# A change to a kernel

A Trainium2 kernel in raw Bass. Each change is traced through the code before it is run; then its result is given, and at the end why.

## The inputs

From the reference program:

~~~python
D_MODEL = 1024
BATCH = 1
SEQ = 256
DEPTH = 2
N_MIXERS = 2
N_RET_LAYERS = (DEPTH + 1) // 2
N_CONV_LAYERS = DEPTH // 2
RET_HEADS = D_MODEL // 256
RET_QK_DIM = D_MODEL // RET_HEADS
RET_V_DIM = 2 * D_MODEL // RET_HEADS
RET_CHUNK = 128
ROPE_BASE = 10000.0
CONV_WIDTH = 31
FF_DIM = 7 * D_MODEL // 2
N_EXPERTS = 8
TOP_K = 2
EPS = 1e-6
kernel_name = "hybrid_retention_conformer_moe"
_drawn_inputs = setup_inputs
def setup_inputs(seed: int = 0) -> dict:
    key = jax.random.key(seed)
    ks = jax.random.split(key, 20)
    f32 = jnp.float32
    D, F, E = D_MODEL, FF_DIM, N_EXPERTS
    ret_in = 2 * RET_HEADS * RET_QK_DIM + 2 * RET_HEADS * RET_V_DIM
    ret_v = RET_HEADS * RET_V_DIM
    def nrm(k, shape, fan_in):
        return jax.random.normal(k, shape, f32) * (fan_in ** -0.5)
    def gain(k, shape):
        return 1.0 + 0.02 * jax.random.normal(k, shape, f32)
    def bias(k, shape):
        return 0.02 * jax.random.normal(k, shape, f32)
    return {
        "x": jax.random.normal(ks[0], (BATCH, SEQ, D), f32),
        "positions": jnp.broadcast_to(jnp.arange(SEQ, dtype=jnp.int32)[None, :], (BATCH, SEQ)),
        "norm_mix_g": gain(ks[1], (DEPTH, D)),
        "norm_ffn_g": gain(ks[2], (DEPTH, D)),
        "final_norm_g": gain(ks[3], (D,)),
        "ret_w_in": nrm(ks[4], (N_RET_LAYERS, D, ret_in), D),
        "ret_w_out": nrm(ks[5], (N_RET_LAYERS, ret_v, D), ret_v),
        "conv_w_pw1": nrm(ks[6], (N_CONV_LAYERS, D, 2 * D), D),
        "conv_b_pw1": bias(ks[7], (N_CONV_LAYERS, 2 * D)),
        "conv_w_dw": nrm(ks[8], (N_CONV_LAYERS, CONV_WIDTH, D), CONV_WIDTH),
        "conv_b_dw": bias(ks[9], (N_CONV_LAYERS, D)),
        "conv_ln_g": gain(ks[10], (N_CONV_LAYERS, D)),
        "conv_ln_b": bias(ks[11], (N_CONV_LAYERS, D)),
        "conv_w_pw2": nrm(ks[12], (N_CONV_LAYERS, D, D), D),
        "conv_b_pw2": bias(ks[13], (N_CONV_LAYERS, D)),
        "ffn_w_gu": nrm(ks[14], (N_RET_LAYERS, D, 2 * F), D),
        "ffn_w_down": nrm(ks[15], (N_RET_LAYERS, F, D), F),
        "moe_w_router": nrm(ks[16], (N_CONV_LAYERS, D, E), D),
        "moe_w_gu": nrm(ks[17], (N_CONV_LAYERS, E, D, 2 * F), D),
        "moe_w_down": nrm(ks[18], (N_CONV_LAYERS, E, F, D), F),
    }
def setup_inputs(seed=0):
    import zlib
    import numpy as np
    out = dict(_drawn_inputs(seed))
    spreads = {}
    factors = {'final_norm_g': 9.07,
     'conv_b_pw1': 3.942,
     'conv_ln_g': 2.844,
     'conv_ln_b': 6.661,
     'conv_b_pw2': 4.827}
    for name, (base, spread) in spreads.items():
        noise = np.random.default_rng([zlib.crc32(name.encode()), seed]).standard_normal(out[name].shape)
        drawn = base * np.exp(spread * noise) if base else spread * noise
        out[name] = __import__('jax').numpy.asarray(drawn.astype(out[name].dtype))
    for name, factor in factors.items():
        out[name] = (out[name] * factor).astype(out[name].dtype)
    return out
~~~

## The kernel

This version passes the check below. Parts that the changes do not touch are left out, as marked.

~~~python
import numpy as np
import concourse.bass as bass
from concourse import mybir
from contextlib import ExitStack
SEQ, D, P = 256, 1024, 128
TILES = SEQ // P
HEADS, DQK, DV = 4, 256, 512
FF, NE = 3584, 8
TAPS = 31
EPS = 1e-6
BANK = 512
DC = D // P
RAW, SPLIT = 6, 3
BLK = 2048
STEPS = FF // BANK
STEP_BLOCKS = 6
B_OUT = 2 * (6 * D // BANK)
B_FFN = B_OUT + 2 * D // 256
B_PW1 = B_FFN + STEPS * STEP_BLOCKS
# ... lines 20 to 30 stand in the diff
S_MAIN = STEPS + SOLO * STEPS
MIXED = 8
ROUND = STEPS + 2
def trunk(nc, x, positions, norm_mix_g, norm_ffn_g, final_norm_g, ret_w_in, ret_w_out, conv_w_pw1,
          conv_b_pw1, conv_w_dw, conv_b_dw, conv_ln_g, conv_ln_b, conv_w_pw2, conv_b_pw2, ffn_w_gu,
          ffn_w_down, moe_w_router, moe_w_gu, moe_w_down, c_mats, c_freq, c_decay, c_route, out):
# ... lines 37 to 39 left out
    with ctx:
        ctx.enter_context(nc.allow_non_contiguous_dma(reason="small vectors"))
        cursor = [(nc.sbuf_base + 63) // 64 * 64]
        def at(name, shape, dt, where=None):
            size = int(np.prod(shape[1:])) * 4
            off = cursor[0] if where is None else where
            if where is None:
                cursor[0] += (size + 63) // 64 * 64
            assert off + size <= nc.sbuf_usable_end, (name, off + size)
            return nc.alloc_sbuf_tensor_at(name, shape, dt, offset=off)
# ... lines 50 to 53 left out
        z_at = cursor[0]
        z = at("z", [P, TILES, D], f32)
        xt_at = cursor[0]
        xx = at("xx", [P, DC, TILES, 2 * P], f32r)
        xh, xl, xmix = xx[:, :, :, 0:P], xx[:, :, :, P:2 * P], xx[:, :, :, HALF:HALF + P]
        gains_at = cursor[0]
        gains = at("gains", [P, 2, D], f32)
        mats = at("mats", [P, 6, P], f32)
        ident, earlier, ones, iota, fold, share = (mats[:, i, :] for i in range(6))
        small = at("small", [48, P], f32)
        smallT = at("smallT", [P, 48], f32)
# ... lines 65 to 70 stand in the diff
        mhalf = at("mhalf", [P, 8], f32)
        stage_at = cursor[0]
        o_at = stage_at
        one_row = at("one_row", [1, P], f32, o_at)
        qk = at("qk", [P, 2, TILES, D], f32, o_at)
        o = at("o", [P, HEADS, TILES, DV], f32, o_at)
        qT = at("qT", [P, 2 * HEADS, SEQ], f32, xt_at)
        kT = at("kT", [P, 2 * HEADS, SEQ], f32, xt_at + 8192)
        oTl = at("oTl", [P, 16, SEQ], f32r, xt_at)
        v_at = o_at + 16384
        v = at("v", [P, HEADS, TILES, DV], f32, v_at)
        oTh = at("oTh", [P, 16, SEQ], f32r, v_at)
# ... lines 83 to 87 left out
        S = at("S", [P, 2, 384], f32, r_at + 8192)
# ... lines 89 to 95 left out
        hT = at("hT", [P, 4, TILES, 2 * P], f32r, stage_at)
        hTh, hTl, hTmix = hT[:, :, :, 0:P], hT[:, :, :, P:2 * P], hT[:, :, :, HALF:HALF + P]
        sgate = at("sgate", [P, TILES, BANK], f32, stage_at + 8192)
        hid = at("hid", [P, TILES, BANK], f32, stage_at + 12288)
        gate_in, up_in = sgate[:, 0, :], hid[:, 0, :]
        gateT = sgate[:, 1, 0:2 * P].rearrange("p (c n) -> p c n", c=4)
        hidT = hid[:, 1, 0:2 * P].rearrange("p (c n) -> p c n", c=4)
# ... lines 103 to 114 stand in the diff
        hT32 = at("hT32", [P, DC, SEQ], f32, conv_at + 16384)
        m_at = conv_at + 24576
        yh = at("yh", [P, 2, D], f32r, m_at)
        yl = at("yl", [P, 2, D], f32r, m_at + 8192)
        spare = [at("spare0", [P, BLK], f32, m_at), at("spare1", [P, BLK], f32, conv_at + 8192),
                 at("spare2", [P, BLK], f32, m_at + 8192), at("spare3", [P, BLK], f32, conv_at + 16384)]
        ring = raw + spare
        onehot = at("onehot", [P, TILES, 2 * P], f32r, m_at + 16384)
        onehotT = at("onehotT", [P, 2, SEQ], f32r, m_at + 18432)
        identr = at("identr", [P, P], f32r, m_at + 20480)
        wr = at("wr", [P, DC, NE], f32, m_at + 20992)
# ... lines 126 to 130 left out
        lgT = at("lgT", [NE, SEQ], f32, m_at + 21632)
# ... lines 132 to 139 left out
        z_rows = nc.dram_tensor("z_rows", (SEQ + 1, D), f32, kind="Internal").ap()
        table = nc.dram_tensor("slot_table", (2 * NE * P, 1), f32, kind="Internal").ap()
        by_slot = table.rearrange("(p n) o -> p (n o)", p=P)
        xg = at("xg", [P, 4, D], f32, conv_at)
# ... lines 144 to 148 left out
        both = at("both", [P, TILES], f32, m_at + 21760)
# ... lines 150 to 165 left out
        bank = [ctx.enter_context(nc.psum_tensor(f"bank{i}", [P, BANK], f32)) for i in range(8)]
        def sem(name):
            return ctx.enter_context(nc.semaphore(name))
# ... lines 169 to 172 left out
        pe_done = sem("pe_done")
        whi_read = sem("whi_read")
        L = {n: sem(f"ld_{n}") for n in ("x0", "x1", "pos", "gain0", "gain1", "gain2", "gain3", "gain4", "mats", "ident",
# ... lines 176 to 182 left out
        z_done = sem("z_done")
# ... lines 184 to 205 left out
        hid_done = sem("hid_done")
        hT_ps = sem("hT_ps")
        hTh_done = sem("hTh_done")
        hTl_done = sem("hTl_done")
        small_ps = sem("small_ps")
# ... lines 211 to 217 stand in the diff
        pad_set = sem("pad_set")
        y_done = sem("y_done")
        mu_ps = sem("mu_ps")
        yc_done = sem("yc_done")
        sq_done = sem("sq_done")
# ... lines 223 to 290 left out
        scat_ps = sem("scat_ps")
        dve_seq = sem("dve_seq")
        act_seq = sem("act_seq")
        out_done = sem("out_done")
        QKT = [6, 7, 0, 1, 2, 3, 4, 5]
# ... lines 296 to 306 stand in the diff
        SCAT_LAST = [bank[0], bank[2], bank[4], bank[5]]
        SIDE_BANKS = [bank[1], bank[3]]
        SIDE_DOWN = [[bank[6], bank[7]], [bank[1], bank[3]]]
        SCAT_SIDE = [bank[6], bank[7], bank[1], bank[3]]
        SIDE_ROWS = [b[:, :].rearrange("p (c t n) -> p c t n", c=2, t=2) for b in SCAT_SIDE]
# ... lines 312 to 319 left out
        def landings(block, six=0):
            place = home(block, six)
            split_in_two = sum(home(b) == place for b in range(B_PW1, min(B_PW2, block + 1)))
            if isinstance(six, int) and block < B_MOE + MOE_BLOCKS:
                return sum(home(b) == place for b in range(block + 1)) + split_in_two
            count = block // RAW + 1 + split_in_two
            if block >= B_MOE:
                first = range(B_MOE, B_MOE + MOE_BLOCKS)
                count += sum(home(b) == place for b in first) - sum(b % RAW == place for b in first)
# ... lines 329 to 331 left out
        def steps_of(part):
            each = (STEPS - 1) // PARTS
            return range(part * each, (part + 1) * each)
# ... lines 335 to 351 left out
        def _(sp):
            for t in range(TILES):
                sp.dma_start(res[:, t, :], x[0, t * P:(t + 1) * P, :]).then_inc(L[f"x{t}"], 16)
# ... lines 355 to 372 left out
            for n in range(12):
                for half in range(2):
                    load(2 * n + half, cols(ret_w_in[0], half, n * BANK))
                if n == 0:
                    sp.dma_start(posi[:, :], positions[0].rearrange("(t p) -> p t", p=P)).then_inc(L["pos"], 16)
                    sp.dma_start(freq[:, :], c_freq.partition_broadcast(P)).then_inc(L["freq"], 16)
                    for i, w in enumerate((conv_b_dw, conv_ln_g, conv_ln_b)):
                        sp.dma_start(small[i * DC:(i + 1) * DC, :], w[0].rearrange("(c p) -> c p", p=P)).then_inc(L["small"], 16)
                    sp.dma_start(small[3 * DC:5 * DC, :], conv_b_pw1[0].rearrange("(c p) -> c p", p=P)).then_inc(L["small"], 16)
                    sp.dma_start(small[5 * DC:6 * DC, :], norm_ffn_g[1].rearrange("(c p) -> c p", p=P)).then_inc(L["small"], 16)
                    sp.dma_start(wdw[:, :, :], conv_w_dw[0].rearrange("k (c p) -> (k c) p", p=P)
                                 .rearrange("(a r) p -> r a p", a=2)).then_inc(L["wdw"], 16)
# ... lines 385 to 463 left out
            for t in range(TILES):
                for h in range(2):
                    sp.wait_ge(z_done, 16 + 2 * t + h + 1)
                    cols = slice(h * BANK, (h + 1) * BANK)
# ... lines 468 to 470 left out
        def _(pool):
# ... lines 472 to 479 left out
            root(0)
            for h in range(HEADS):
                pool.wait_ge(gr_var, h + 1)
                nc.gpsimd.tensor_tensor(gr[:, 1, 2 * h:2 * h + 2], gr[:, 0, 2 * h:2 * h + 2], mhalf[:, 0:2],
                                        ALU.pow).then_inc(gr_rstd, 1)
# ... lines 485 to 490 stand in the diff
            nc.gpsimd.memset(rk[:, 5, 0, :], 0.0).then_inc(moe_set, 1)
            nc.gpsimd.memset(fill[:, :], float(SEQ)).then_inc(fill_set, 1)
            nc.gpsimd.memset(tot[:, 0:1], 0.0).then_inc(yh_done, 2)
            nc.gpsimd.memset(tot[:, 1:2], 0.0).then_inc(yl_done, 2)
            nc.gpsimd.memset(tot[:, 2:3], 0.0).then_inc(scat_ps, 2)
# ... lines 496 to 499 left out
            def build_onehot(dst, place):
                for h in range(2):
                    for n in range(2 * TILES):
                        at_ = n % 2 * P + h * HALF
                        last = nc.gpsimd.tensor_scalar(dst[:, n // 2, at_:at_ + HALF], iota[:, h * HALF:(h + 1) * HALF],
# ... lines 505 to 507 left out
            def own(ins):
                seq[0] += 1
                ins.then_inc(pool_seq, 1)
                pool.wait_ge(pool_seq, seq[0])
            pool.wait_ge(fill_set, 1)
            nc.gpsimd.dma_start(by_slot, fill[:, :]).then_inc(table_set, 16)
            nc.gpsimd.dma_start(z_rows[SEQ:SEQ + 1, :].rearrange("o (a n) -> (o a) n", a=2),
# ... lines 515 to 553 left out
            for h in range(2):
                nc.gpsimd.dma_start(flat[1][h * HALF:(h + 1) * HALF, :], by_slot[0:HALF, :]).then_inc(table_read, 16)
# ... lines 556 to 584 left out
        def _(act):
            seq = [0]
            def own(ins):
                seq[0] += 1
                ins.then_inc(act_seq, 1)
                act.wait_ge(act_seq, seq[0])
            act.dma_start(mats[:, 0, :], c_mats[:, 0, :]).then_inc(L["ident"], 16)
            act.dma_start(gains[0:1, 0, :], norm_mix_g[0:1, :]).then_inc(L["gain0"], 16)
            act.dma_start(mats[:, 1:6, :], c_mats[:, 1:6, :]).then_inc(L["mats"], 16)
            def squares(k, tiles=range(TILES)):
                for t in tiles:
                    if k == 0:
                        act.wait_ge(L[f"x{t}"], 16)
# ... lines 598 to 602 left out
            def hi(base, six=0):
                base, six = absolute(base, six)
                place = home(base, six)
                act.wait_ge(landed_in[place], 16 * landings(base, six) + 16 * six)
                if base >= SPLIT:
                    act.wait_ge(whi_read, base - SPLIT + 1 + 6 * six)
                    act.wait_ge(lo_done, base - SPLIT + 1 + 6 * six)
                nc.scalar.activation(whi[base % SPLIT][:, :], ring[place][:, :], ACT.Copy).then_inc(hi_done, 1)
            def xh_evac(k, tiles=range(TILES)):
                for t in tiles:
                    for q in range(2):
                        act.wait_ge(zT_done, 4 * k + 2 * t + q + 1)
                        nc.scalar.activation(xh[:, 4 * q:4 * q + 4, t, :],
                                             bank[2 * t + q][:, :].rearrange("p (c n) -> p c n", c=4),
                                             ACT.Copy).then_inc(xh_done, 1)
# ... lines 618 to 621 left out
            act.dma_start(gains[:, 1, :], norm_ffn_g[0].partition_broadcast(P)).then_inc(L["gain1"], 16)
            act.dma_start(decay[:, :, :], c_decay).then_inc(L["decay"], 16)
            hi(1)
            def vg(n):
                act.wait_ge(pe_done, 2 * n + 2)
# ... lines 627 to 632 left out
            for n in range(1, 12):
                hi(2 * n)
                hi(2 * n + 1)
                if n == 1:
                    act.wait_ge(small_ps, 1)
                    nc.scalar.activation(smallT[:, :], bank[4][:, 256:304], ACT.Copy).then_inc(small_sb, 1)
                    nc.scalar.activation(wdwT[:, :], bank[4][:, 0:248], ACT.Copy).then_inc(small_sb, 1)
# ... lines 640 to 647 left out
            for h in range(HEADS):
                act.wait_ge(qkT_done, 2 * h + 1)
                nc.scalar.activation(qT[:, 2 * h:2 * h + 2, :], bank[QKT[2 * h]][:, :].rearrange("p (c n) -> p c n", c=2),
                                     ACT.Copy).then_inc(qTc, 1)
            def gate(h):
                for t in range(TILES):
                    act.wait_ge(o_free, 2 * h + t + 1)
                    act.wait_ge(gr_rstd, h + 1)
                    nc.scalar.activation(o[:, h, t, :], o[:, h, t, :], ACT.Copy,
                                         scale=gr[:, 1, 2 * h + t:2 * h + t + 1]).then_inc(gated, 1)
            def oTh_evac(h):
                for t in range(TILES):
                    act.wait_ge(oT_ps, 2 * h + t + 1)
                    nc.scalar.activation(oTh[:, 4 * h:4 * h + 4, t * P:(t + 1) * P],
                                         bank[6 + t][:, :].rearrange("p (c n) -> p c n", c=4), ACT.Copy).then_inc(oTh_done, 1)
# ... lines 663 to 677 left out
            act.wait_ge(z_done, 4)
            act.dma_start(gains[:, 0, :], norm_mix_g[1].partition_broadcast(P)).then_inc(L["gain2"], 16)
# ... lines 680 to 683 left out
            act.dma_start(gains[:, 1, :], norm_ffn_g[1].partition_broadcast(P)).then_inc(L["gain3"], 16)
            def silu(s, before, tiles, scaled=False):
                act.wait_ge(pe_done, before)
# ... lines 687 to 695 left out
            def hTh_evac(s, tiles):
                act.wait_ge(hT_ps, 2 * s)
                for t in range(tiles):
                    last = nc.scalar.activation(hTh[:, :, t, :],
                                                bank[2 + t][:, :].rearrange("p (c n) -> p c n", c=4), ACT.Copy)
# ... lines 701 to 710 left out
            hi(B_FFN + 2)
            hi(B_FFN + 3)
            hi(B_FFN + 4)
            silu(None, B_FFN + 2, TILES, True)
            hi(B_FFN + 5)
            hTh_evac(1, TILES)
            hi(B_FFN + 6)
            hi(B_FFN + 7)
            hi(B_FFN + 8)
            silu(1, B_FFN + 6, TILES, True)
            hi(B_FFN + 9)
            with act.Fori(0, STEPS - 2) as i:
                step(B_FFN + 10, i + 2, i)
# ... lines 724 to 775 stand in the diff
                nc.scalar.activation(sq[:, c, :], y[:, c, :], ACT.Square).then_inc(sq_done, 1)
            for t in range(TILES):
                act.wait_ge(lnr_done, 1)
                nc.scalar.activation(diag[:, t, :], ident, ACT.Copy, scale=lnv[:, 1, t:t + 1]).then_inc(lnd_done, 1)
            for c in range(DC):
                act.wait_ge(yn_done, c + 1)
                own(nc.scalar.activation(y[:, c, :], y[:, c, :], ACT.Silu, bias=smallT[:, 2 * DC + c:2 * DC + c + 1],
                                         scale=smallT[:, DC + c:DC + c + 1]))
                nc.scalar.activation(xh[:, c, :, :], y[:, c, :].rearrange("p (t n) -> p t n", t=TILES), ACT.Copy).then_inc(vh_done, 1)
            hi(B_PW2 + 3)
            hi(B_MOE)
            hi(B_MOE + 1)
            for t in range(TILES):
# ... lines 789 to 791 left out
                nc.scalar.activation(hT32[:, 0:4, t * P:(t + 1) * P],
                                     bank[2 * t][:, :].rearrange("p (c n) -> p c n", c=4), ACT.Copy).then_inc(hT32_done, 1)
            squares(3, (1,))
            for t in range(TILES):
                act.wait_ge(lgT_ps, t + 1)
                nc.scalar.activation(lgT[:, t * P:(t + 1) * P], bank[4 + t][0:NE, 0:P], ACT.Copy).then_inc(lgT_done, 1)
            for t in range(TILES):
                act.wait_ge(z_done, 12 + 2 * t + 2)
                act.wait_ge(rstd_done, 6 + t + 1)
                nc.scalar.activation(z[:, t, :], z[:, t, :], ACT.Copy, scale=rstd[:, t:t + 1]).then_inc(zn_done, 1)
            hi(B_MOE + 2)
            nc.scalar.activation(identr[:, :], ident, ACT.Copy).then_inc(identr_done, 1)
            act.wait_ge(lg_max, 1)
            nc.scalar.activation(rk[:, 0, :, :], rk[:, 7, :, :], ACT.Exp).then_inc(ex_done, 1)
            nc.scalar.activation(warm[:, 0:1], smallT[:, 0:1], ACT.Silu)
# ... lines 807 to 809 left out
            def xh_gathered(e, banks=bank):
                for q in range(2):
                    act.wait_ge(gather_ps, 2 * e + q + 1)
                    nc.scalar.activation(xh[:, 4 * q:4 * q + 4, 0, :], banks[q][:, :].rearrange("p (c n) -> p c n", c=4),
                                         ACT.Copy).then_inc(xeh_done, 1)
# ... lines 815 to 820 left out
            def ohT_evac(e, tiles):
                act.wait_ge(ohT_ps, e + 1)
                nc.scalar.activation(onehotT[:, 0:tiles, :],
                                     bank[6][:, 0:tiles * SEQ].rearrange("p (s n) -> p s n", s=tiles),
                                     ACT.Copy).then_inc(ohT_done, 1)
            def y_hi(used):
                act.wait_ge(pe_done, used)
                for n in range(2):
                    nc.scalar.activation(yh[:, 0, n * BANK:(n + 1) * BANK], DOWN[0][n][:, :], ACT.Copy).then_inc(yh_done, 1)
            def y_hi2(used):
                act.wait_ge(pe_done, used)
# ... lines 832 to 860 left out
            def gate_out(s, before):
                act.wait_ge(pe_done, before)
                act.wait_ge(hid_done, 2 * s)
                act.wait_ge(hT_ps, 2 * s)
                nc.scalar.activation(gate_in, bank[0][:, :], ACT.Copy).then_inc(silu_done, 1)
            def up_out(before):
                act.wait_ge(pe_done, before)
                nc.scalar.activation(up_in, bank[2][:, :], ACT.Copy).then_inc(hid_done, 1)
# ... lines 869 to 872 left out
            def hidT_hi(s):
                act.wait_ge(hid_done, 2 * s)
                nc.scalar.activation(hT[:, :, 0, HALF:P], hidT, ACT.Copy).then_inc(hTh_done, 1)
# ... lines 876 to 901 left out
            def side_gates_out(before):
                act.wait_ge(pe_done, before)
                nc.scalar.activation(side_hid[:, 1, :], SIDE_BANKS[1][:, :], ACT.Copy).then_inc(gate1_out, 1)
# ... lines 905 to 914 left out
            def hidden_hi(s, kind):
                if kind == FEW:
                    act.wait_ge(hid_done, hids(s))
                    nc.scalar.activation(hT[:, :, 0, HALF:P], hidT, ACT.Copy).then_inc(hTh_done, 1)
                else:
                    hTh_evac(s, 1)
            def gates(s, before, kind):
                act.wait_ge(pe_done, before)
                act.wait_ge(hid_done, hids(s))
                if kind == FEW:
                    act.wait_ge(hT_ps, 2 * s)
                    nc.scalar.activation(gate_in, bank[0][:, :], ACT.Copy).then_inc(silu_done, 1)
                else:
                    nc.scalar.activation(sgate[:, 0, :], bank[0][:, :], ACT.Silu).then_inc(silu_done, 3)
            def ups(s, before, kind):
                if kind == FEW:
                    up_out(before)
                    act.wait_ge(hT_ps, 2 * s + 1)
                    nc.scalar.activation(gate_sum, halves_of(bank[0])[0], ACT.Copy).then_inc(silu_done, 1)
# ... lines 934 to 939 left out
            def turned(s, kind):
                if kind == FEW:
# ... lines 942 to 944 left out
                    nc.scalar.activation(up_sum, halves_of(bank[2])[0], ACT.Copy).then_inc(hid_done, 1)
# ... lines 946 to 986 left out
            def side_y_hi():
                act.wait_ge(side_done, 1)
                act.wait_ge(tile1_free, 2 * MAINS)
                for n in range(2):
                    nc.scalar.activation(yh[:, 0, n * BANK:(n + 1) * BANK], SIDE_DOWN[0][n][:, :], ACT.Copy).then_inc(yh_done, 1)
                nc.scalar.activation(yh[:, 1, :], acc[:, :], ACT.Copy).then_inc(side_yh_done, 1)
# ... lines 993 to 1001 left out
            def main_onehotT_out(i):
                act.wait_ge(ohT_ps, i + SOLO + 1)
                nc.scalar.activation(onehotT[:, 0, :], bank[3][:, 0:SEQ], ACT.Copy).then_inc(ohT_done, 1)
# ... lines 1005 to 1072 left out
            nc.scalar.activation(onehotT[:, 0, :], bank[5][:, 0:SEQ], ACT.Copy).then_inc(ohT_done, 1)
            act.wait_ge(side_ohT_ps, 1)
            nc.scalar.activation(side_onehotT[:, :, :], bank[4][:, :].rearrange("p (s n) -> p s n", s=2),
                                 ACT.Copy).then_inc(side_ohT_done, 1)
            act.wait_ge(side_gather_ps, 1)
            for q in range(4):
                for t, xb in enumerate((xb0, xb1)):
                    nc.scalar.activation(xb[:, 2 * q:2 * q + 2, 0:P], SIDE_ROWS[q][:, :, t, :],
                                         ACT.Copy).then_inc(side_xh_done, 1)
# ... lines 1082 to 1104 left out
            act.wait_ge(pe_done, B_MOE + MOE_BLOCKS * NE)
            for n in range(2):
                nc.scalar.activation(last_yh[:, n * BANK:(n + 1) * BANK], DOWN[0][n][:, :], ACT.Copy).then_inc(yh_done, 1)
            squares(4)
        @block.vector
        def _(dve):
            seq = [0]
            def own(ins):
                seq[0] += 1
                ins.then_inc(dve_seq, 1)
                dve.wait_ge(dve_seq, seq[0])
            def lo(base, six=0):
                base, six = absolute(base, six)
                dve.wait_ge(hi_done, base + 1 + 6 * six)
                if base >= SPLIT:
                    dve.wait_ge(pe_done, base - SPLIT + 1 + 6 * six)
# ... lines 1121 to 1125 left out
            def normalise(k, t, halves=(0, 1)):
                dve.wait_ge(L[f"gain{k}"], 16)
                dve.wait_ge(rstd_done, 2 * k + t + 1)
                for h in halves:
                    cols = slice(h * BANK, (h + 1) * BANK)
                    nc.vector.scalar_tensor_tensor(z[:, t, cols], res[:, t, cols], rstd[:, t:t + 1],
                                                   gains[:, k % 2, cols], ALU.mult, ALU.mult).then_inc(z_done, 1)
# ... lines 1133 to 1146 left out
            def normalise_first(t):
                dve.wait_ge(gain_ps, 1)
                dve.wait_ge(rstd_done, t + 1)
                for h in range(2):
                    cols = slice(h * BANK, (h + 1) * BANK)
                    nc.vector.scalar_tensor_tensor(z[:, t, cols], res[:, t, cols], rstd[:, t:t + 1],
                                                   bank[4 + h][:, :], ALU.mult, ALU.mult).then_inc(z_done, 1)
# ... lines 1154 to 1161 left out
            dve.wait_ge(L["pos"], 16)
            dve.wait_ge(L["freq"], 16)
# ... lines 1164 to 1182 left out
            def rope(n):
                dve.wait_ge(pe_done, 2 * n + 2)
# ... lines 1185 to 1213 left out
            dve.wait_ge(L["decay"], 16)
# ... lines 1215 to 1259 left out
            def residual(n, used, banks=DOWN):
                for t in range(TILES):
                    if t == 0:
                        dve.wait_ge(half_down, n)
                    else:
                        dve.wait_ge(pe_done, used)
# ... lines 1266 to 1279 left out
            def times_gain(k, t):
                dve.wait_ge(L[f"gain{k}"], 16)
                dve.wait_ge(res_done, 2 * k - 1 + t)
                for h in range(2):
                    cols = slice(h * BANK, (h + 1) * BANK)
                    nc.vector.tensor_tensor(z[:, t, cols], res[:, t, cols], gains[:, k % 2, cols], ALU.mult).then_inc(z_done, 1)
# ... lines 1286 to 1289 left out
            dve.wait_ge(pe_done, B_FFN)
# ... lines 1291 to 1296 left out
            def hidden_scaled(s, used):
                dve.wait_ge(pe_done, used)
# ... lines 1299 to 1303 left out
            def hidden(s, used, tiles):
                dve.wait_ge(pe_done, used)
# ... lines 1306 to 1322 left out
            def vl(c):
                dve.wait_ge(vh_done, c + 1)
                nc.vector.tensor_tensor(xl[:, c, :, :], y[:, c, :].rearrange("p (t n) -> p t n", t=TILES),
                                        xh[:, c, :, :].bitcast(f32), ALU.subtract).then_inc(vl_done, 1)
            for b in range(2, 6):
# ... lines 1328 to 1336 stand in the diff
            lo(B_PW1 - 2)
            hTl_evac(STEPS, TILES)
            lo(B_PW1 - 1)
            lo(B_PW1)
            residual(2, B_PW1)
            xl_evac(2)
            for b in range(1, 4):
                lo(B_PW1 + b)
            dve.wait_ge(small_sb, 2)
            dve.wait_ge(pad_set, 1)
            def glu(q):
# ... lines 1348 to 1355 stand in the diff
            def tap(c, k):
                if k:
                    dve.wait_ge(tap_seq, done[c])
                else:
                    dve.wait_ge(u_done, c + 1)
                w = wdwT[:, k * DC + c:k * DC + c + 1]
                if k == 0:
                    ins = nc.vector.tensor_scalar(y[:, c, :], uT[:, c, 0:SEQ], w, smallT[:, c:c + 1], ALU.mult, ALU.add)
                else:
                    ins = nc.vector.scalar_tensor_tensor(y[:, c, :], uT[:, c, k:k + SEQ], w, y[:, c, :], ALU.mult, ALU.add)
                ins.then_inc(tap_seq, 1)
                count[0] += 1
                done[c] = count[0]
            glu(0)
            lo(B_PW1 + 4)
            for k in range(7):
                if k == 4:
                    lo(B_PW1 + 5)
                tap(0, k)
                tap(1, k)
            glu(1)
            lo(B_PW1 + 6)
            for k in range(5):
                if k == 3:
                    lo(B_PW1 + 7)
                tap(0, 7 + k)
                tap(2, k)
                tap(1, 7 + k)
                tap(3, k)
            glu(2)
            for k in range(8):
                tap(0, 12 + k)
                tap(1, 12 + k)
                tap(2, 5 + k)
            glu(3)
# ... lines 1391 to 1409 stand in the diff
                                    ALU.mult).then_inc(wr_done, 1)
            dve.wait_ge(mu_ps, 1)
            for c in range(DC):
                nc.vector.tensor_tensor(y[:, c, :], y[:, c, :], bank[0][:, 0:SEQ], ALU.subtract).then_inc(yc_done, 1)
            dve.wait_ge(var_ps, 1)
# ... lines 1415 to 1418 left out
            for c in range(DC):
                nc.vector.tensor_tensor(y[:, c, :], y[:, c, :], bank[3][:, 0:SEQ], ALU.mult).then_inc(yn_done, 1)
                if c >= 2:
                    vl(c - 2)
                if c in (4, 6):
                    lo(B_PW2 + c // 2 - 1)
            for c in range(DC - 2, DC):
                vl(c)
            lo(B_PW2 + 3)
            dve.wait_ge(L["bias2"], 16)
            for t in range(TILES):
                last = nc.vector.tensor_tensor(res[:, t, :], res[:, t, :], bias2[:, :], ALU.add)
# ... lines 1431 to 1435 left out
            dve.wait_ge(pe_done, B_MOE)
# ... lines 1437 to 1445 left out
            dve.wait_ge(L["route"], 16)
# ... lines 1447 to 1528 left out
            def shares():
# ... lines 1530 to 1645 left out
            def main_hidden(s, used, kind):
                if kind == FULL:
                    dve.wait_ge(pe_done, used)
# ... lines 1649 to 1655 left out
            def side_hidden(n, used):
                dve.wait_ge(pe_done, used)
# ... lines 1658 to 1873 left out
        def _(pe):
# ... lines 1875 to 1889 left out
            def columns(base, acc, half, ready=None, tiles=TILES, six=0):
# ... lines 1891 to 1899 left out
                last.then_inc(pe_done, 1)
            def rows(base, ah, al, first_chunk, start, stop, six=0, banks=DOWN):
# ... lines 1902 to 1928 left out
                low(1).then_inc(pe_done, 1)
# ... lines 1930 to 1937 left out
            def expert_gates(base, half, need, six):
                pe.wait_ge(hi_done, base + 1 + 6 * six)
                with pe.If(need < 1):
                    block_columns(base, bank[0], half, 0, HALF_FULL, six, final=True).then_inc(pe_done, 1)
                with pe.Else():
                    with pe.If(need > 1):
                        block_columns(base, bank[1], half, 1, FULL, six)
                    block_columns(base, bank[0], half, 0, FULL, six, final=True).then_inc(pe_done, 1)
            def expert_ups(base, half, need, six):
                pe.wait_ge(hi_done, base + 1 + 6 * six)
                with pe.If(need < 1):
                    block_columns(base, bank[2], half, 0, HALF_FULL, six, final=True).then_inc(pe_done, 1)
                with pe.Else():
# ... lines 1951 to 1955 left out
                    block_columns(base, bank[2], half, 0, FULL, six, final=True).then_inc(pe_done, 1)
# ... lines 1957 to 1981 left out
            def expert_rows(base, first_chunk, stop, need, six):
                pe.wait_ge(hi_done, base + 1 + 6 * six)
                with pe.If(need < 1):
                    block_rows(base, first_chunk, stop, 0, HALF_FULL, six, final=True).then_inc(pe_done, 1)
                with pe.Else():
# ... lines 1987 to 1991 left out
                    block_rows(base, first_chunk, stop, 0, FULL, six, final=True).then_inc(pe_done, 1)
            def turn(k):
                for t in range(TILES):
                    for c in range(DC):
                        if c % 4 == 0:
                            pe.wait_ge(z_done, 4 * k + 2 * t + c // 4 + 1)
# ... lines 1998 to 2002 left out
            pe.wait_ge(L["gain0"], 16)
# ... lines 2004 to 2007 left out
            pe.wait_ge(L["ident"], 16)
            turn(0)
            for n in range(3):
# ... lines 2011 to 2014 left out
                if n == 0:
                    pe.wait_ge(L["mats"], 16)
                    pe.wait_ge(L["wdw"], 16)
                    pe.wait_ge(L["small"], 80)
                    for a in range(2):
                        nc.tensor.transpose(bank[4][:, a * 124:(a + 1) * 124], wdw[:, a, :], ident[0:124, 0:124])
                    nc.tensor.transpose(bank[4][:, 256:304], small[:, :], ident[0:48, 0:48]).then_inc(small_ps, 1)
# ... lines 2022 to 2048 left out
            def values(h):
# ... lines 2050 to 2064 left out
                nc.tensor.matmul(dst[:, :], S[:, h % 2, SEQ:384], v[:, h, 1, :], start=False, stop=True).then_inc(o_ps, 1)
# ... lines 2066 to 2164 left out
            def channels(q, half):
                base = B_PW1 + 2 * q + half
                acc = [bank[pw1_bank(q) + m][:, 0:SEQ].rearrange("p (t n) -> p t n", t=TILES) for m in range(4)]
# ... lines 2168 to 2182 left out
                for m in range(4):
                    for c in range(4):
                        kc, wl = 4 * half + c, wlo[base % SPLIT][:, c * BANK + m * P:c * BANK + (m + 1) * P]
                        last = nc.tensor.matmul(acc[m], wl, xh[:, kc, :, :], start=False, stop=kc == DC - 1)
                last.then_inc(pe_done, 1)
            for q in range(4):
                if q >= 2:
                    pe.wait_ge(u_done, 2 * q - 2)
                for half in range(2):
# ... lines 2192 to 2218 stand in the diff
                    last = nc.tensor.matmul(bank[1 + t][:, 0:1], sq[:, c, t * P:(t + 1) * P], share[:, 0:1],
                                            start=c == 0, stop=c == DC - 1)
            last.then_inc(var_ps, 1)
            for t in range(TILES):
                pe.wait_ge(lnd_done, t + 1)
                last = nc.tensor.matmul(bank[3][:, t * P:(t + 1) * P], ones, diag[:, t, :], start=True, stop=True)
            last.then_inc(lnb_ps, 1)
            for r in range(4):
                base = B_PW2 + r
                pe.wait_ge(hi_done, base + 1)
                for c in range(2):
                    kc = 2 * r + c
                    for part, ready in ((xh, vh_done), (xl, vl_done)):
                        pe.wait_ge(ready, kc + 1)
                        for t in range(TILES):
                            for n in range(2):
                                last = nc.tensor.matmul(DOWN[t][n][:, :], part[:, kc, t, :],
# ... lines 2236 to 2247 left out
                last.then_inc(pe_done, 1)
# ... lines 2249 to 2308 left out
            def scatter(e, tiles, banks=SCAT, back=onehotT, halves=(0, 1)):
                for n in halves:
                    cols = slice(n * BANK, (n + 1) * BANK)
                    pe.wait_ge(yl_done, 2 * e + n + 1)
                    for t in range(TILES):
                        for s in range(tiles):
                            dst, where = banks[2 * t + n][:, :], back[:, s, t * P:(t + 1) * P]
# ... lines 2316 to 2329 left out
            def opening_gates(e, need):
                six = STEPS * e
                for half in range(2):
# ... lines 2333 to 2335 left out
                    with pe.If(need < 1):
                        block_columns(base, bank[0], half, 0, HALF_FULL, six, final=True).then_inc(pe_done, 1)
                    with pe.Else():
                        with pe.If(need > 1):
                            block_columns(base, bank[0], half, 0, FULL, six)
                        with pe.Else():
                            block_columns(base, bank[0], half, 0, FULL, six, final=True).then_inc(pe_done, 1)
            def expert(e, need):
# ... lines 2344 to 2354 left out
                with pe.If(need > 1):
                    pe.wait_ge(xel2_done, wide_before(pe, e) + 1)
                    gates_first(1, six).then_inc(pe_done, 2)
# ... lines 2358 to 2411 left out
            def main_columns(base, dst, half, need, six):
                pe.wait_ge(hi_done, base + 1 + 6 * six)
                with pe.If(need < 1):
                    block_columns(base, dst, half, 0, HALF_FULL, six, final=True).then_inc(pe_done, 1)
                with pe.Else():
                    block_columns(base, dst, half, 0, FULL, six, final=True).then_inc(pe_done, 1)
# ... lines 2418 to 2429 left out
            def main_rows(base, first_chunk, stop, need, six):
                pe.wait_ge(hi_done, base + 1 + 6 * six)
                with pe.If(need < 1):
                    block_rows(base, first_chunk, stop, 0, HALF_FULL, six, final=True).then_inc(pe_done, 1)
                with pe.Else():
                    block_rows(base, first_chunk, stop, 0, FULL, six, final=True).then_inc(pe_done, 1)
# ... lines 2436 to 2454 left out
            def side_columns(base, half, need, six):
# ... lines 2456 to 2466 left out
                columns_lo(base, SIDE_BANKS[0], half, 2, FULL).then_inc(pe_done, 1)
            def side_fold(need, n):
                pe.wait_ge(gate1_out, n)
                with pe.If(need > 2):
                    nc.tensor.matmul(SIDE_BANKS[1][:, :], ident, side_hid[:, 1, :], start=True, stop=True).then_inc(gate1_ps, 1)
                with pe.Else():
                    nc.tensor.matmul(SIDE_BANKS[1][:, :], fold, side_hid[:, 1, :], start=True, stop=True).then_inc(gate1_ps, 1)
# ... lines 2474 to 2480 left out
            def side_rows(base, r, need, six):
# ... lines 2482 to 2496 left out
                rows_lo(base, 2 * r, False, 0, FULL, SIDE_DOWN, side_hT).then_inc(pe_done, 1)
# ... lines 2498 to 2638 left out
~~~

## The check

Each version is built for the chip and then run in the instruction-level simulator with its race detector on. The run must end, and the outputs must be finite and agree with the reference within bounds. A version can fail by a data race, a semaphore race, a deadlock, NaN or inf, wrong values, a read of memory that it has not written, or a refusal by the build. The simulator fills memory that was never written with NaN and refuses most reads of bytes that still belong to an earlier tile. The race detector takes semaphore waits and drains, with what follows from them, as order. Queue order serves between TensorE's matmuls and transposes, except in the row-tile case below; on another engine it does not order a compute instruction's write after an earlier compute instruction's read, whatever the distance. It also counts as data races, when nothing orders them, two engines on one PSUM bank and 32-partition quadrant, reads included; two matmuls from different row tiles of one tiling mode into one bank and quadrant; and two Pool instructions in which different Q7 cores both read or both write the same 16 partitions, the cores being counted from each operand's start partition. A wait on an engine's compute instruction covers its earlier compute instructions. Most reads of SBUF or PSUM bytes last written under another tensor's name are refused, padding included.

## Change 1, to the kernel above

~~~diff
--- before.py
+++ after.py
@@ -20,11 +20,15 @@
 B_PW2 = B_PW1 + 8
 B_MOE = B_PW2 + 4
 PAD = TAPS - 1
+PHASE = (PAD + SEQ) // 2
 FULL, HALF_FULL = 1, 2
 FEW, WIDE = 3, 4
 MOE_BLOCKS = STEPS * STEP_BLOCKS
 HALF = P // 2
-VECTOR_CHUNKS = 5
+VECTOR_CHUNKS = 4
+GROUPS = 2 * (DC - VECTOR_CHUNKS)
+EARLY_GROUPS = 5
+SHIFTS = (TAPS + 1) // 2
 QUARTER = D // 4
 SOLO, MAINS, SIDE = 3, 4, 7
 B_MAIN = B_MOE + SOLO * MOE_BLOCKS
@@ -65,6 +69,7 @@
         wdw = at("wdw", [124, 2, P], f32)
         wdwT = at("wdwT", [P, TAPS * DC], f32)
         ss = at("ss", [P, 2], f32)
+        group_bias = at("group_bias", [P, GROUPS], f32, cursor[0] - 32)
         ms = at("ms", [P, 2], f32)
         rstd = at("rstd", [P, 2], f32)
         lnv = at("lnv", [P, 2, 2], f32)
@@ -103,12 +108,19 @@
         gate_sum = sgate[:, 1, 2 * P:4 * P].rearrange("p (c n) -> p c n", c=4)
         up_sum = hid[:, 1, 2 * P:4 * P].rearrange("p (c n) -> p c n", c=4)
         conv_at = stage_at + 16384
-        sig = at("sig", [P, 4, SEQ], f32, conv_at)
+        sig_tiles = [at("sig0", [P, 2, SEQ], f32, stage_at + 8192),
+                     at("sig1", [P, 2, SEQ], f32, conv_at + 24576 + 16384)]
         y = at("y", [P, DC, SEQ], f32, z_at)
         sq = at("sq", [P, DC, SEQ], f32, conv_at + 8192)
         unread = at("unread", [P, TILES, D], f32, conv_at + 16384)
         unread3 = at("unread3", [P, TILES, D], f32, conv_at)
-        uT = at("uT", [P, DC, PAD + SEQ], f32, conv_at + 16384)
+        uT = at("uT", [P, VECTOR_CHUNKS, PAD + SEQ], f32, stage_at + 10240)
+        most_phases = at("most_phases", [P, GROUPS - 1, PHASE], f32, gains_at)
+        last_phases = at("last_phases", [P, PHASE], f32, stage_at + 14816)
+        phases = [most_phases[:, g, :] for g in range(GROUPS - 1)] + [last_phases[:, :]]
+        group_taps = at("group_taps", [P, GROUPS, TAPS + 1], f32, conv_at + 46208)
+        group_mats = [at(f"group_mats{g}", [P, SHIFTS * P], f32, where) for g, where in enumerate(
+            [conv_at + 32768, conv_at, conv_at + 8192, conv_at + 16384, conv_at + 24576, stage_at, xt_at, xt_at + 8192])]
         bias2 = at("bias2", [P, D], f32, conv_at + 16384 + 9152 + 8192)
         warm = lnv[:, 0, :]
         diag = at("diag", [P, 8, P], f32, stage_at + 8192)
@@ -211,7 +223,9 @@
         small_sb = sem("small_sb")
         sig_done = sem("sig_done")
         u_done = sem("u_done")
-        diag_done = sem("diag_done")
+        early_mats = sem("early_mats")
+        late_mats = sem("late_mats")
+        phases_done = sem("phases_done")
         tap_done = sem("tap_done")
         tap_seq = sem("tap_seq")
         y_pe = sem("y_pe")
@@ -296,11 +310,10 @@
         OB = [0, 2, 0, 0]
         DOWN_R = [[bank[2], bank[3]], [bank[4], bank[5]]]
         DOWN = [[bank[4], bank[5]], [bank[6], bank[7]]]
-        PE_TAPS = [(c, k) for c in range(VECTOR_CHUNKS, DC) for k in range(TAPS)]
         def pw1_bank(q):
             return 4 * ((q + 1) % 2)
-        def taps_to(chunk):
-            return sum(c <= chunk for c, k in PE_TAPS)
+        def sig(c):
+            return sig_tiles[c % 4 // 2][:, c % 2, :]
         SCAT = bank[4:8]
         SCAT_MAIN = [bank[1], bank[4], bank[3], bank[5]]
         ROWS_MAIN = [bank[0], bank[2]]
@@ -485,6 +498,9 @@
             root(1)
             root(2)
             nc.gpsimd.memset(uT[:, :, 0:PAD], 0.0).then_inc(pad_set, 1)
+            pool.wait_ge(z_done, 12)
+            for g in range(GROUPS):
+                nc.gpsimd.memset(phases[g][:, 0:PAD // 2], 0.0).then_inc(pad_set, 1)
             nc.gpsimd.memset(zeros[:, :].bitcast(f32), 0.0).then_inc(moe_set, 1)
             nc.gpsimd.memset(onehotT[:, :, :].bitcast(f32), 0.0).then_inc(moe_set, 1)
             nc.gpsimd.memset(comb[:, :, 0:1], 0.0).then_inc(moe_set, 1)
@@ -724,52 +740,73 @@
             hi(B_PW1 - 2)
             hTh_evac(STEPS, TILES)
             hi(B_PW1 - 1)
-            act.dma_start(bias2[:, :], conv_b_pw2[0].partition_broadcast(P)).then_inc(L["bias2"], 16)
             hi(B_PW1)
             squares(2)
             hi(B_PW1 + 1)
             xh_evac(2)
             act.dma_start(wr[:, :, :], moe_w_router[0].rearrange("(c p) e -> p c e", p=P)).then_inc(L["wr"], 16)
             act.dma_start(route[:, :], c_route.partition_broadcast(P)).then_inc(L["route"], 16)
-            act.wait_ge(z_done, 12)
-            act.dma_start(gains[:, 0, :], final_norm_g.partition_broadcast(P)).then_inc(L["gain4"], 16)
             def gate_sigmoid(q):
                 act.wait_ge(pe_done, B_PW1 + 2 * q + 2)
                 for m in range(2):
                     c = 2 * q + m
-                    nc.scalar.activation(sig[:, c % 4, :], bank[pw1_bank(q) + 2 + m][:, 0:SEQ], ACT.Sigmoid,
+                    nc.scalar.activation(sig(c), bank[pw1_bank(q) + 2 + m][:, 0:SEQ], ACT.Sigmoid,
                                          bias=smallT[:, 4 * DC + c:4 * DC + c + 1]).then_inc(sig_done, 1)
+            def group_mat(g, shares=(0, TAPS + 1)):
+                for j in range(*shares):
+                    last = nc.scalar.activation(group_mats[g][:, j * HALF:(j + 1) * HALF], fold[:, 0:HALF], ACT.Copy,
+                                                scale=group_taps[:, g, j:j + 1])
+                if shares[1] == TAPS + 1:
+                    last.then_inc(late_mats, 1)
+            def split_phases(c):
+                act.wait_ge(u_done, c + 1)
+                act.wait_ge(pad_set, GROUPS + 1)
+                for h in range(2):
+                    g = 2 * (c - VECTOR_CHUNKS) + h
+                    for r in range(2):
+                        last = nc.scalar.activation(phases[g][r * HALF:(r + 1) * HALF, PAD // 2:PHASE],
+                                                    y[h * HALF:(h + 1) * HALF, c, r:SEQ:2], ACT.Copy)
+                last.then_inc(phases_done, 1)
+            def tap_out(c):
+                act.wait_ge(tap_done, 2 * (c - VECTOR_CHUNKS) + 2)
+                for h in range(2):
+                    g = 2 * (c - VECTOR_CHUNKS) + h
+                    for part in range(2):
+                        lanes = slice(part * HALF, (part + 1) * HALF)
+                        last = nc.scalar.activation(y[h * HALF:(h + 1) * HALF, c, 1 - part:SEQ:2],
+                                                    bank[c][lanes, h * P:(h + 1) * P], ACT.Identity,
+                                                    bias=group_bias[lanes, g:g + 1])
+                last.then_inc(y_pe, 1)
             hi(B_PW1 + 2)
             hi(B_PW1 + 3)
             hi(B_PW1 + 4)
             gate_sigmoid(0)
+            act.wait_ge(early_mats, EARLY_GROUPS)
+            group_mat(5, (0, 8))
             hi(B_PW1 + 5)
+            group_mat(5, (8, 16))
             hi(B_PW1 + 6)
             gate_sigmoid(1)
+            group_mat(5, (16, 24))
             hi(B_PW1 + 7)
-            def build(m):
-                c, k = PE_TAPS[m]
-                if m >= 8:
-                    act.wait_ge(tap_done, m - 7)
-                nc.scalar.activation(diag[:, m % 8, :], ident, ACT.Copy,
-                                     scale=wdwT[:, k * DC + c:k * DC + c + 1]).then_inc(diag_done, 1)
-            def tap_out(c):
-                act.wait_ge(tap_done, taps_to(c))
-                nc.scalar.activation(y[:, c, :], bank[c][:, 0:SEQ], ACT.Identity,
-                                     bias=smallT[:, c:c + 1]).then_inc(y_pe, 1)
-            for m in range(8):
-                build(m)
+            group_mat(5, (24, TAPS + 1))
             gate_sigmoid(2)
             hi(B_PW2)
+            split_phases(4)
+            split_phases(5)
             gate_sigmoid(3)
-            for m in range(8, len(PE_TAPS)):
-                build(m)
-                c, k = PE_TAPS[m]
-                if k == 10 and c < 7:
-                    hi(B_PW2 + c - VECTOR_CHUNKS + 1)
-                if k == 8 and c > VECTOR_CHUNKS:
-                    tap_out(c - 1)
+            group_mat(6)
+            split_phases(6)
+            split_phases(7)
+            group_mat(7)
+            tap_out(4)
+            act.dma_start(bias2[:, :], conv_b_pw2[0].partition_broadcast(P)).then_inc(L["bias2"], 16)
+            hi(B_PW2 + 1)
+            tap_out(5)
+            hi(B_PW2 + 2)
+            tap_out(6)
             tap_out(7)
+            act.dma_start(gains[:, 0, :], final_norm_g.partition_broadcast(P)).then_inc(L["gain4"], 16)
             nc.scalar.activation(warm[:, 0:1], smallT[:, 0:1], ACT.Silu)
             for c in range(DC):
                 act.wait_ge(yc_done, c + 1)
@@ -1328,9 +1365,29 @@
                 lo(B_FFN + b)
                 if b == 4:
                     hidden_scaled(0, B_FFN + 4)
+            def group_tables():
+                for h in range(2):
+                    of = slice(h * HALF, (h + 1) * HALF)
+                    for r in range(2):
+                        lanes = slice(r * HALF, (r + 1) * HALF)
+                        nc.vector.tensor_copy(
+                            group_taps[lanes, h:GROUPS:2, 1 - r:TAPS + 1 - r],
+                            wdwT[of, :].rearrange("p (k c) -> p c k", c=DC)[:, VECTOR_CHUNKS:DC, :])
+                        nc.vector.tensor_copy(group_bias[lanes, h:GROUPS:2], smallT[of, VECTOR_CHUNKS:DC])
+                nc.vector.memset(group_taps[0:HALF, :, 0:1], 0.0)
+                own(nc.vector.memset(group_taps[HALF:P, :, TAPS:TAPS + 1], 0.0))
+            def early_mat(g):
+                nc.vector.tensor_tensor(group_mats[g][:, :].rearrange("p (j n) -> p j n", n=HALF),
+                                        fold[:, 0:HALF].unsqueeze(1).to_broadcast([P, TAPS + 1, HALF]),
+                                        group_taps[:, g, :].unsqueeze(2).to_broadcast([P, TAPS + 1, HALF]),
+                                        ALU.mult).then_inc(early_mats, 1)
+            dve.wait_ge(pe_done, B_FFN)
+            group_tables()
+            early_mat(0)
             hTl_evac(1, TILES)
             for b in range(6, 10):
                 lo(B_FFN + b)
+                early_mat(b - 5)
             hidden_scaled(1, B_FFN + 8)
             with dve.Fori(0, STEPS - 2) as i:
                 step(B_FFN + 10, i + 2, i)
@@ -1348,8 +1405,9 @@
                 for m in range(2):
                     c = 2 * q + m
                     dve.wait_ge(sig_done, c + 1)
-                    nc.vector.scalar_tensor_tensor(uT[:, c, PAD:PAD + SEQ], bank[pw1_bank(q) + m][:, 0:SEQ],
-                                                   smallT[:, 3 * DC + c:3 * DC + c + 1], sig[:, c % 4, :],
+                    u = uT[:, c, PAD:PAD + SEQ] if c < VECTOR_CHUNKS else y[:, c, :]
+                    nc.vector.scalar_tensor_tensor(u, bank[pw1_bank(q) + m][:, 0:SEQ],
+                                                   smallT[:, 3 * DC + c:3 * DC + c + 1], sig(c),
                                                    ALU.add, ALU.mult).then_inc(u_done, 1)
             done = [0] * VECTOR_CHUNKS
             count = [0]
@@ -1391,19 +1449,14 @@
             for k in range(11):
                 tap(0, 20 + k)
                 tap(1, 20 + k)
-                if k < 3:
-                    tap(2, 13 + k)
+                if k < 1:
+                    tap(2, 13)
                 else:
-                    tap(3, 2 + k)
-            for k in range(15):
-                tap(4, 2 * k)
-                tap(2, 16 + k)
-                tap(4, 2 * k + 1)
-                tap(3, 13 + k)
-            tap(3, 28)
-            tap(4, 30)
-            tap(3, 29)
-            tap(3, 30)
+                    tap(3, 4 + k)
+            for k in range(16):
+                tap(2, 14 + k)
+                tap(3, 15 + k)
+            tap(2, 30)
             lo(B_PW2)
             dve.wait_ge(L["wr"], 16)
             nc.vector.tensor_tensor(wr[:, :, :], wr[:, :, :], smallT[:, 5 * DC:6 * DC].unsqueeze(2).to_broadcast([P, DC, NE]),
@@ -2192,27 +2245,27 @@
                     channels(q, half)
             def mean_sum(c, first, last):
                 return nc.tensor.matmul(bank[0][:, 0:SEQ], share, y[:, c, :], start=first, stop=last)
-            pe.wait_ge(pad_set, 1)
-            for m, (c, k) in enumerate(PE_TAPS):
-                if k == 0:
-                    pe.wait_ge(u_done, c + 1)
-                if (c, k) == (7, 12):
-                    pe.wait_ge(u_done, 8)
-                    pe.wait_ge(tap_seq, 91)
-                    mean_sum(0, True, False)
-                    mean_sum(1, False, False)
-                    for n in range(2):
-                        pe.wait_ge(y_pe, n + 1)
-                        mean_sum(VECTOR_CHUNKS + n, False, False)
-                pe.wait_ge(diag_done, m + 1)
-                last = nc.tensor.matmul(bank[c][:, 0:SEQ], diag[:, m % 8, :], uT[:, c, k:k + SEQ],
-                                        start=k == 0, stop=k == TAPS - 1)
+            for g in range(GROUPS):
+                c, h = VECTOR_CHUNKS + g // 2, g % 2
+                pe.wait_ge(phases_done, g // 2 + 1)
+                if g < EARLY_GROUPS:
+                    pe.wait_ge(early_mats, g + 1)
+                else:
+                    pe.wait_ge(late_mats, g - EARLY_GROUPS + 1)
+                for m in range(SHIFTS):
+                    last = nc.tensor.matmul(bank[c][:, h * P:(h + 1) * P], group_mats[g][:, m * P:(m + 1) * P],
+                                            phases[g][:, m:m + P], start=m == 0, stop=m == SHIFTS - 1)
                 last.then_inc(tap_done, 1)
+            pe.wait_ge(u_done, 8)
+            pe.wait_ge(tap_seq, 91)
+            mean_sum(0, True, False)
+            mean_sum(1, False, False)
+            for n in range(DC - VECTOR_CHUNKS):
+                pe.wait_ge(y_pe, n + 1)
+                mean_sum(VECTOR_CHUNKS + n, False, False)
             pe.wait_ge(tap_seq, TAPS * VECTOR_CHUNKS)
-            for c in range(2, VECTOR_CHUNKS):
-                mean_sum(c, False, False)
-            pe.wait_ge(y_pe, 3)
-            mean_sum(7, False, True).then_inc(mu_ps, 1)
+            mean_sum(2, False, False)
+            mean_sum(3, False, True).then_inc(mu_ps, 1)
             for c in range(DC):
                 pe.wait_ge(sq_done, c + 1)
                 for t in range(TILES):
~~~

### Trace

1. Hunks in order.
- Constants: PHASE = 143, VECTOR_CHUNKS 5→4, GROUPS = 8, EARLY_GROUPS = 5, SHIFTS = 16.
- `group_bias`, 32 bytes at `cursor[0] - 32`, behind `ss`.
- `sig` becomes two tiles. `uT` moves to stage_at+10240. New are `most_phases` at gains_at, `last_phases`, `group_taps`, and eight `group_mats` of 8192 bytes.
- `diag_done` gives way to `early_mats`, `late_mats`, `phases_done`; `PE_TAPS` and `taps_to` go, `sig(c)` comes.
- Pool: `z_done` wait and eight pad memsets on `pad_set`.
- ACT: `bias2` and `gain4` DMAs move; `group_mat`, `split_phases`, new `tap_out`.
- DVE: `group_tables`, `early_mat`; glu writes `y` for c >= 4; new tap order.
- PE: 8 x 16 matmuls into banks 4 to 7, mean sums reordered.

2. Small spaces. `ss` holds 8 bytes in a 64-byte slot, so its last 32 bytes fit 8 biases. sig0 covers stage_at+8192..10240, `uT` 4 x 286 x 4 = 4576 bytes to 14816, `last_phases` 572 bytes to 15388, inside the 16384 of stage. `most_phases` is 7 x 143 x 4 = 4004 bytes, inside `gains[:, 0, :]` (4096). These close.

3. Does the arithmetic give the convolution? Phase r at column j holds padded input 2j+r; the data start at 15 = PAD/2. The tables give gt[r=0, j] = w[j-1] and gt[r=1, j] = w[j], with zeros at (0,0) and (1,31). Matmul m, output half 0, column s: up[2s+2m]·w[2m-1] + up[2s+2m+1]·w[2m], which is time 2s+1. Half 1: up[2s+2m]·w[2m] + up[2s+2m+1]·w[2m+1], time 2s. `1 - part:SEQ:2` puts them at odd and even. The last m = 15 reads columns 15..142, in range. `group_bias[lanes, g]` with g = 2(c-4)+h agrees with `h:GROUPS:2`. `fold[:, 0:HALF]` must carry ones at p%64 = n; its `fold` use for summing halves fits that, though `c_mats` is not printed.

4. Tap counts: 7x2 = 14, +5x4 = 34, +8x3 = 58, +11x3 = 91; chunks 0 and 1 are complete at 91, as `pe.wait_ge(tap_seq, 91)` wants. Chunk 2 runs 0..4, 5..12, 13, 14..29, 30; chunk 3 runs 0..4, 5..14, 15..30. Total 91+32+1 = 124 = 31x4. Closed.

5. Phases and gains. Do pad memsets hit live gain2? `pool.wait_ge(z_done, 12)` follows the four k=2 products. `split_phases` waits `pad_set` 9 = 1+8. The gain4 DMA follows `tap_out(7)`, hence tap_done 8, after every phase read. Does `tap_out` overwrite `y` while an ACT read is pending? phases_done → PE → tap_done → ACT orders it.

6. PSUM. Group 0 writes bank 4, read by glu(2) for c=4; phases_done 1 follows u_done 5. Bank 5 is freed by u_done 6, before phases_done 2. Banks 6 and 7 were read by `gate_sigmoid(2)`, earlier on ACT. The second start in one bank clears bits and leaves data, as the Trainium skill's PSUM page says; the first group is already complete. Bank 0 waits `u_done` 8.

7. Deadlock? `hi(B_PW2+1)` needs lo_done through B_PW1+6 and `hi(B_PW2+2)` through B_PW1+7; both precede DVE's long taps. `gate_sigmoid(3)` comes after `split_phases(5)`, which needs only glu(2), before glu(3) on DVE. `late_mats` reaches 1, 2, 3 for groups 5, 6, 7. No cycle appears.

8. Do the matrices fall on live bytes when written? DVE waits `pe_done, B_FFN` before the early ones, after the reads of `oTh` at conv_at. `wdwT` is read without `small_sb`, but ACT wrote it before later `hi` calls, which PE waited for before pe_done reached B_FFN. g5 (hT bytes) is written by ACT after pe_done B_PW1+2; g6 and g7 (xx bytes) after B_PW1+8. `bias2` lies in g0 and its DMA follows tap_done 2. These close.

9. Do the early matrices survive until PE reads them? `early_mat(1)` to `early_mat(4)` run beside lo(B_FFN+6..9), near the start of the FFN. PE reads them after all of channels. Between stands ACT's `squares(2)`, after `hi(B_PW1)`. The discard tensors are `unread` at conv_at+16384, 8192 bytes, and `unread3` at conv_at, 8192 bytes. group_mats[3] is exactly conv_at+16384..24576, group_mats[1] exactly conv_at..8192. The body of `squares`, lines 598 to 602, is left out, so its destination is not printed. The names and the squares(3) position, when spare3's bytes are needed for weights or hT32, fit `unread3` for k=3 and `unread` otherwise. The two printed discard tensors each cover an early matrix in full. The old layout tolerated this, since old `uT` data and `sig` were written after squares(2). The new one writes the matrices before it, and nothing rewrites group_mats[3] afterwards.

10. Which failure would that be? ACT's squares(2) follows the residual, whose chain covers the early DVE writes, and PE's reads come after later ACT signals. That is ordered, so no race is reported; PE's group 3 matmul would meet bytes last written under `unread`, a refused read.

11. Other overlaps: `group_taps` shares bytes with `lgT`, written by ACT only after `group_mat(7)`. sig1 shares bytes with `onehot`, built later. Whether Pool's early `fill`, `tot` or `zeros` share `group_taps` bytes is in left-out lines. Diag slots 0 and 1 lie on sig0, already consumed, and stop before `uT`.

12. Weighing: arithmetic, counts, PSUM and queue order hold. The outstanding item is the life of group_mats[3] (or [1]) across `squares(2)`; it turns on unprinted lines, but both visible discard tensors coincide with an early matrix, and the fault would be met on every schedule. The forecast is a refused read of another tensor's bytes, with some chance left that squares(2) discards elsewhere.

Verdict before the run: it reads memory that it has not written, or goes out of bounds (chance of passing: 36 in 100).

### Result

The version passed the check. It also gave the right result on a Trainium2 chip.

## Why change 1 passed

A near version failed with a data race:

~~~text
PsumBankConflict: PSUM bank conflict (core 0): Activation READ(bank4) and the earlier PE WRITE(bank4) both use PSUM bank 4, partitions 0-31, and nothing orders them: the earlier instruction is PE instruction #2393 and engine Activation is only synchronized with PE instructions through #2377.
Prior Instruction I-9299 :  PE Matmult out=[dt.float32@bank4_set+128:[[512, 128], [1, 128]]] in=[dt.float32@most_phases_106_set+158:[[1001, 128], [1, 128]], dt.float32@group_mats1_110_set+1920:[[2048, 128], [1, 128]]] start_tensor_calc=False stop_tensor_calc=True tile_size=(128, 128) tile_position=(0, 0)  update:S[tap_done]++1
[cut]
~~~

From that version to this one:

~~~diff
--- before.py
+++ after.py
@@ -769,7 +769,7 @@
                 last.then_inc(phases_done, 1)
             def tap_out(c):
+                act.wait_ge(tap_done, 2 * (c - VECTOR_CHUNKS) + 2)
                 for h in range(2):
                     g = 2 * (c - VECTOR_CHUNKS) + h
-                    act.wait_ge(tap_done, g + 1)
                     for part in range(2):
                         lanes = slice(part * HALF, (part + 1) * HALF)
~~~

The easiest break is in PSUM. Groups 2(c-4) and 2(c-4)+1 fill the two 128-column halves of one bank, `bank[c][:, h * P:(h + 1) * P]`, and `tap_out(c)` reads that bank on ScalarE. Disjoint columns are no protection: the task's checker rule and the Trainium skill's PSUM page both go by bank and 32-partition quadrant.

`act.wait_ge(tap_done, 2 * (c - VECTOR_CHUNKS) + 2)` stands before both halves. Each group adds one to `tap_done`, so chunk 4 waits for 2, chunk 7 for 8. No later group writes that bank.

The near version waited `g + 1` inside the `h` loop. For g = 0 that is 1, so ScalarE read bank 4 while PE could still run group 1. The message shows this. The PE write starts at bank4 column 128 and uses `group_mats1` at element 1920 = 15 x 128, with phases at 158 = 143 + 15: group 1, m = 15. It is #2393. ScalarE was synchronised through #2377, sixteen matmuls earlier, hence the last of group 0. The named write is therefore exactly the one that the second `tap_done` count covers.

The trace in hindsight. Step 9 went wrong. It says the names and the squares(3) position "fit `unread3` for k=3 and `unread` otherwise", and so gave `squares(2)` a destination that no printed line gives. Step 12 admits that the fault turns on unprinted lines, yet still makes it the forecast. The printed lines showed only two declared discard tensors, with no write to either, so they supported no fault. The pass shows that the refused read of steps 10 and 12 does not occur; which destination `squares(2)` uses remains unprinted.

Step 6 checked PE's start against earlier readers of banks 4 to 7, but never `tap_out`'s read against the second group in the same bank. "The first group is already complete" settles the has_written bits only. Step 5 used that wait only for the phase reads before the gain4 DMA and for `y`. The printed `tap_out`, beside the group loop's `last.then_inc(tap_done, 1)`, closes the bank risk before any run.

The other counts recheck: 91 and 124 taps, `pad_set` 9, 4004 and 15388 bytes.

To carry over. When two accumulation groups are packed into column halves of one PSUM bank, and the second group does not wait for the read of the first, check that the evacuating engine's first read waits for the last group in that bank, not for the group whose columns it reads.
